# A change to a kernel

A Trainium2 kernel in raw Bass. Each change is traced through the code before it is run; then its result is given, and at the end why.

## The inputs

From the reference program:

~~~python
D_MODEL = 1024
BATCH = 1
SEQ = 256
DEPTH = 2
GRID_W = 64
QBLOCK = 128
NORM_EPS = 1e-6
ROPE_THETA = 10000.0
NEG_INF = -1e30
MLA_HEADS = 8
MLA_Q_RANK = 384
MLA_KV_RANK = 256
MLA_NOPE = 64
MLA_ROPE = 32
MLA_V = 64
DIL_PAIRS = ((128, 1), (512, 4), (2048, 16))
DIL_HALF = 64
DIL_SLOTS = 4
DIL_GROUPS = len(DIL_PAIRS)
DIL_HEADS = DIL_SLOTS * DIL_GROUPS
DIL_HEAD_DIM = 64
GQA_HEADS = 16
GQA_KV_HEADS = 4
GQA_HEAD_DIM = 64
FFN_HIDDEN = -(-8 * D_MODEL // (3 * 256)) * 256
IN_A = MLA_Q_RANK + MLA_KV_RANK + MLA_ROPE
IN_B = 3 * DIL_HEADS * DIL_HEAD_DIM
MIX_IN = IN_A + IN_B
MIX_OUT = MLA_HEADS * MLA_V + DIL_SLOTS * DIL_HEAD_DIM
N_EVEN = (DEPTH + 1) // 2
N_ODD = DEPTH // 2
D_FF = 2816
FFN_RES_WEIGHT = 0.5
GM_WIDTH = 512
GM_GROUPS = 4
GM_CHUNK = 128
RET_HEADS = 4
RET_DK = 64
RET_DV = 128
RET_CHUNK = 128
NSA_HEADS = 8
NSA_KV = 2
NSA_REP = NSA_HEADS // NSA_KV
NSA_DH = 64
CMP_LEN = 32
CMP_STRIDE = 16
CMP_HIDDEN = 128
SLC_BLOCK = 64
N_SELECT = 16
WINDOW = 512
def setup_inputs(seed=0):
    out = dict(first_inputs(seed))
    for name, value in second_inputs(seed + 1).items():
        if name != "x":
            out[name + "_2"] = value
    return out
def setup_inputs(seed=0):
    import zlib
    import numpy as np
    out = dict(_drawn_inputs(seed))
    spreads = {}
    factors = {'mla_q_norm': 8.0,
     'mla_kv_norm': 5.252,
     'mix_norm_c': 5.724,
     'gqa_q_norm': 8.0,
     'gqa_k_norm': 8.0}
    for name, (base, spread) in spreads.items():
        noise = np.random.default_rng([zlib.crc32(name.encode()), seed]).standard_normal(out[name].shape)
        drawn = base * np.exp(spread * noise) if base else spread * noise
        out[name] = __import__('jax').numpy.asarray(drawn.astype(out[name].dtype))
    for name, factor in factors.items():
        out[name] = (out[name] * factor).astype(out[name].dtype)
    return out
~~~

## The kernel

This version passes the check below. Parts that the changes do not touch are left out, as marked.

~~~python
from contextlib import ExitStack
import concourse.bass as bass
import numpy as np
from concourse import mybir
F32 = mybir.dt.float32
F32R = mybir.dt.float32r
ALU = mybir.AluOpType
ACT = mybir.ActivationFunctionType
AX_X = mybir.AxisListType.X
P = 128
S = 256
D = 1024
M = S // P
KC = D // P
TILE = 2048
EPS = 1e-6
NEG = -1e30
H1, DK1, ROPE1 = 8, 96, 32
RQ, RKV = 384, 256
DG, DS = 3, 4
H2, G2 = 16, 4
FF = 2816
NF = FF // P
FFN_TILES = NF + NF // 2
FFN_ROUNDS = (NF // 2 - 3) // 2
LINKS = 73
POWERS_GQA = 6
POWERS = 7
SLOT_HEADS = (0, 2, 1, 3)
HN, NCMP = 8, 15
HR = 4
LAYERS = 2
class Plan:
    def __init__(self):
        self.tile, self.step, self.act, self.dve, self.tb = {}, {}, {}, {}, {}
        self.tiles = 0
        self.last_step = []
        self.drains = []
        self.copies = []
    def weights(self, name, drains, steps_per_tile=1):
        self.tile[name], self.step[name] = self.tiles, len(self.drains)
        for i, who in enumerate(drains):
            if i % steps_per_tile == 0:
                self.tiles += 1
                self.last_step.append(len(self.drains))
            self.last_step[-1] = len(self.drains)
            self.drains.append(who)
    def batches(self, name, who):
        self.tb[name] = len(self.copies)
        self.copies += who
def ffn_drains():
    return "DD" + "DD-" * (NF // 2 - 1) + "-"
# ... lines 53 to 77 left out
WIN_DRAINS = "DDAAAADDAAAADDDDA"
# ... lines 79 to 88 left out
TILES = PLAN1.tiles + LAYERS * PLAN2.tiles + 2
# ... lines 90 to 96 left out
        def base(a, b):
            return 0 if l is None else a + b * k
# ... lines 99 to 107 left out
    def later(self, pairs):
        out = Numbers(self.l)
        out.tile0_third = self.tile0_third + 2 * pairs
        out.step0 = self.step0 + 6 * pairs
        out.dve0 = self.dve0 + 4 * pairs
        return out
    def slot(self, tile):
        return (self.tile0_slot + tile) % 3
    def landed(self, tile):
        return 16 * (self.tile0_third + (self.tile0_slot + tile) // 3 + 1)
    def tile_no(self, tile):
        return 3 * self.tile0_third + self.tile0_slot + tile
    def last_step(self, tile):
        if tile < 0:
            return tile
        return self.plan.last_step[tile] if tile < self.plan.tiles else len(self.plan.drains) + tile - self.plan.tiles
    def drained(self, step, who):
        n = "".join(self.plan.drains)[:max(step, 0)].count(who)
        return (self.act0 if who == "A" else self.dve0) + n
    def copied(self, tb, who):
        other = "D" if who == "A" else "A"
        copies = self.plan.copies
        if tb < 0:
            return (self.tb_act0 if who == "A" else self.tb_dve0) + tb
        return (self.tb_act0 if who == "A" else self.tb_dve0) + sum(c != other for c in copies[:tb])
    def bank(self, tb):
        return 6 + (self.tb0_parity + tb) % 2
    def quarters(self, stage):
        order = ((0, 0), (0, 1), (1, 0), (1, 1)) if stage in ("n0", "n2") else ((0, 0), (1, 0), (0, 1), (1, 1))
        tb = self.plan.tb[stage]
        return [(tb + j, m, q, self.bank(tb + q) if m == 0 else 2 + q) for j, (m, q) in enumerate(order)]
AG_MLA, AG_DIL, AG_GQA, AG_NSA = 0, 4, 10, 18
# ... lines 140 to 142 left out
    def rope(pos, dim):
        freqs = (f32(10000.0) ** (-np.arange(0, dim, 2, dtype=f32) / f32(dim))).astype(f32)
        ang = (pos.astype(f32)[:, None] * freqs[None, :]).astype(f32)
        return np.cos(ang).astype(f32), np.sin(ang).astype(f32)
    def halves(a):
        return np.swapaxes(a.reshape(M, P, *a.shape[1:]), 0, 1)
# ... lines 149 to 184 left out
def build(nc, stream, xin, misc, dilb, second, gains, mlag, small, rows, out):
    ctx = ExitStack()
    with ctx:
        base = [16896]
        def gain_no(n):
            return n if type(n) is int and n < 5 else n - 1
        def at(name, off, cols, dt=F32, shape=None):
            t = nc.alloc_sbuf_tensor_at(name, [P, cols], dt, offset=base[0] + off)
            a = t[:, :]
            if shape:
                names = "abcdef"[:len(shape)]
                a = a.rearrange(f"p ({' '.join(names)}) -> p {' '.join(names)}", **dict(zip(names, shape)))
            return a
        K = 1024
        ctx.enter_context(nc.sbuf_tensor("fence", [P, 207 * 256], F32))
# ... lines 200 to 207 left out
        CM = 108 * K
# ... lines 209 to 215 left out
        def little(name, cols, shape=None):
            a = at(name, off[0], cols, F32, shape)
            off[0] += -(-cols * 4 // 32) * 32
            assert off[0] <= 111 * K
            return a
# ... lines 221 to 232 left out
        A = 111 * K
# ... lines 234 to 283 left out
        cbias = tab2[:, 3072:3312].rearrange("p (m h n) -> p m h n", m=M, h=HN)
# ... lines 285 to 299 left out
        nq = at("nq", A + 47 * K, 4 * S, shape=(4, S))
# ... lines 301 to 321 left out
        kcs = at("kcs", L2 + 736, NCMP)
# ... lines 323 to 325 left out
        pb = [ctx.enter_context(nc.psum_tensor(f"bank{i}", [P, 512], F32))[:, :] for i in range(8)]
        def sem(name):
            return ctx.enter_context(nc.semaphore(name))
# ... lines 329 to 387 left out
        cs_done = sem("cs_done")
# ... lines 389 to 403 left out
        def rows3(t, kc, w):
            return t[:, 0:kc * w].rearrange("p (k n) -> p k n", k=kc)
        def bank2(i):
            return pb[i].rearrange("p (a n) -> p a n", a=2)
        def pt_part(g, b):
            if g["nk"] == P:
                return g["pt"][:, :, 0, :]
            return g["pt"][:, 2 * b:2 * b + 2, :, :].rearrange("p h k q -> p (h k) q")
        def mla_groups():
            out = []
            for m in range(M):
                for q in range(2):
                    i = len(out)
                    hs = [4 * q + h for h in range(4)]
                    out.append(dict(
                        q=[mqT[0:DK1, h, m * P:m * P + P] for h in hs], k=[mkT[0:DK1, h, :] for h in hs],
                        v=lambda h, kt, q=q: mkv[:, kt, 4 * q + h, 64:128], nk=S, p=P0[i % 2], pt=PT0[i % 2],
                        scale=DK1 ** -0.5, bias=None, out=ocat[:, m, 256 * q:256 * q + 256].rearrange("p (h d) -> p h d", h=4)))
            return out
# ... lines 423 to 435 left out
        def gqa_groups():
            out = []
            for m in range(M):
                for g in range(G2):
                    i = len(out)
                    r = slice(64 * (g % 2), 64 * (g % 2) + 64)
                    c = 512 * (g // 2) + 64 * (g % 2)
                    o = go[:, m, 512 * (g // 2):512 * (g // 2) + 512].rearrange("p (h b d) -> p h b d", h=4, b=2)[:, :, g % 2, :]
# ... lines 444 to 448 left out
        def nsa_groups():
            out = []
            for m in range(M):
                for br in range(2):
                    for g in range(2):
                        i = len(out)
                        r = slice(64 * g, 64 * g + 64)
                        nk_ = P * (m + 1)
                        out.append(dict(
                            q=[nq[r, h, m * P:m * P + P] for h in range(4)], k=[nk[r, br, 0:nk_]] * 4,
                            v=lambda h, kt, g=g, br=br: nv[:, kt, P * br + 64 * g:P * br + 64 * g + 64], nk=nk_,
                            p=P2[i % 2], pt=PT2[i % 2], scale=1.0, bias=nbias[:, 4 * g:4 * g + 4, P * (1 - m):2 * P],
# ... lines 461 to 483 left out
        def _(pool):
# ... lines 485 to 488 left out
            def power(n, src=ms, dst=rstd, e=half, at_=0):
                pool.wait_ge(ms_ready, powers[0] + 1)
                c = slice(at_, at_ + n)
                pool.tensor_tensor(dst[:, c], src[:, c], e[:, c], ALU.pow).then_inc(rstd_ready, 1)
                powers[0] = powers[0] + 1
            def halves_power():
                power(1)
                power(1, at_=1)
            def one(a, i):
                return a[bass.ds(i, 1)].rearrange("a p n -> (a p) n")
            def next_gain(i):
                pool.wait_ge(y_ready, 4 * i)
                pool.dma_start(gbc, one(gains, i)).then_inc(gain_in, 16)
# ... lines 502 to 550 left out
            with nc.gpsimd.Fori(0, LAYERS) as l:
# ... lines 552 to 563 left out
                B = Numbers(l)
                pool.wait_ge(lay_in, 64 * (l + 1))
                pool.wait_ge(ro_used, l + 1)
                for j, op in enumerate((ALU.mult, ALU.add)):
                    for m in range(M):
                        c = slice(1024 + 512 * j, 1536 + 512 * j)
                        pool.tensor_tensor(rnorm[:, m, :], rnorm[:, m, :], lng[:, c], op).then_inc(pool_link, 1)
                    pool.wait_ge(pool_link, 4 * l + 2 * j + 2)
                pool.wait_ge(drain_act, B.drained(B.plan.step["win"] + 12, "A"))
                pool.tensor_tensor(rg, rg, rnorm, ALU.mult).then_inc(yb_ready, 1)
                for j in range(4):
                    pool.wait_ge(drain_dve, B.drained(B.plan.step["branch"] + 4 + j + 1, "D"))
                    c = slice(2 * j, 2 * j + 2)
                    pool.tensor_tensor(mix[:, c, :], mix[:, c, :], gates[:, 8 + 2 * j:10 + 2 * j, :], ALU.add).then_inc(mix_pool, 1)
                power(2)
# ... lines 579 to 581 left out
        def _(pe):
            def three(o, a, b, first, last):
                pe.matmul(o, a[1], b[0], start=first, stop=False)
                pe.matmul(o, a[0], b[1], start=False, stop=False)
                return pe.matmul(o, a[0], b[0], start=False, stop=last)
            def tile_split(B, tile):
                n = B.tile_no(tile) + 1
                pe.wait_ge(hi_made, n)
                pe.wait_ge(lo_made, n)
            def bank_free(B, step, first):
                for s, who in ((drain_act, "A"), (drain_dve, "D")):
                    n = B.drained(step if first else step - 1, who)
                    if type(n) is not int or n > 0:
                        pe.wait_ge(s, n)
            def features(B, tile, kc, w, c0, act, o, late=None):
                s = B.slot(tile)
                hi, lo = rows3(whi[s], kc, w), rows3(wlo[s], kc, w)
                for c in range(2):
                    for k in range(kc):
                        if late and c == 0 and k == kc // 2:
                            late()
                        cols = slice(c0 + c * P, c0 + c * P + P)
                        last = three(o[:, c, :], (hi[:, k, cols], lo[:, k, cols]), (act[0][:, k, :], act[1][:, k, :]),
                                     k == 0, k == kc - 1)
                return last
            def tokens(B, tile, kc, w, c0, n, act, o, late=None):
                s = B.slot(tile)
                hi, lo = rows3(whi[s], kc, w), rows3(wlo[s], kc, w)
                for m in range(M):
                    for k in range(kc):
                        if late and (m, k) == late[0]:
                            late[1]()
                        t = slice(m * P, m * P + P)
                        last = three(o[:, m, 0:n], (act[0][:, k, t], act[1][:, k, t]), (hi[:, k, c0:c0 + n], lo[:, k, c0:c0 + n]),
                                     k == 0, k == kc - 1)
                return last
            def copied(B, n):
                for s, who in ((tb_act, "A"), (tb_dve, "D")):
                    pe.wait_ge(s, B.copied(n, who))
            def bank_used(B, tb):
                n = B.tb0 + tb
                if type(n) is not int or n >= 2:
                    copied(B, tb - 1)
            def batch(B, tb, blocks, rows=P, bank=None):
                if bank is None:
                    bank_used(B, tb)
                o = pb[B.bank(tb) if bank is None else bank]
                for i, b in enumerate(blocks):
                    last = pe.transpose(o[0:rows, i * P:i * P + P], b, ident)
                last.then_inc(tb_done, 1)
            def keep_warm(n, bank):
                for _ in range(n):
                    pe.matmul(pb[bank][:, 0:P], ident, ident, start=True, stop=True)
            def norm_T(B, stage, n, halves=range(M)):
                for tb, m, q, bank in B.quarters(stage):
# ... lines 637 to 648 left out
            def dense(B, stage, i, kind, kc=8, w=256, c0=0, n=256, act=(yh, yl), per_tile=1, bank=None, alone=False, late=None, follows=False):
                tile, step = B.plan.tile[stage] + i // per_tile, B.plan.step[stage] + i
                tile_split(B, tile)
                bank_free(B, step, (i == 0 and not follows) or alone)
                o = bank2(i % 2 if bank is None else bank)
                if kind == "F":
                    last = features(B, tile, kc, w, c0, act, o, late)
                else:
                    last = tokens(B, tile, kc, w, c0, n, act, o, late)
                last.then_inc(step_done, 1)
            def ffn(B, stage, f, norm_stage):
                t0 = B.plan.tile[stage]
                t0_batches = B.plan.tb[norm_stage]
                up_banks = ((0, 1), (6, 7))
                def up(B, tile, bank, first=False, late=None):
# ... lines 664 to 667 left out
                    for c in range(2):
                        o = bank2(up_banks[bank][c])
                        for k in range(8):
                            if late and c == 0 and k == 4:
                                late()
                            cols = slice(c * P, c * P + P)
                            if k:
                                pe.matmul(o[:, 0, :], lo[:, k, cols], yh[:, k, :], start=False, stop=False, skip_group_check=True)
                            last = pe.matmul(o, hi[:, k, cols], ysp[:, :, k, :], start=k == 0, stop=k == 7)
                            if k == 0:
                                pe.matmul(o[:, 0, :], lo[:, k, cols], yh[:, k, :], start=False, stop=False, skip_group_check=True)
                    last.then_inc(step_done, 1)
                def down(B, chunks, i, tile):
                    tile_split(B, t0 + tile)
# ... lines 682 to 685 left out
                    for j in range(4):
                        m, n = j // 2, j % 2
                        t, c = slice(m * P, m * P + P), slice(n * 512, n * 512 + 512)
                        for k in range(2):
                            last = three(pb[2 + j], (hh[i % 2][:, k, t], hl[i % 2][:, k, t]), (hi[:, k, c], lo[:, k, c]),
                                         i == 0 and k == 0, ends and k == 1)
                        if ends and j < 3:
                            last.then_inc(acc_done, 1)
                    last.then_inc(step_done, 1)
                def pair(B, chunks, i):
                    up(B, 3 * i - 1, 0)
                    up(B, 3 * i, 1)
                    down(B, chunks, i - 1, 3 * i + 1)
                copied(B, t0_batches + 2)
                up(B, 0, 0, True, lambda: copied(B, t0_batches + 4))
                up(B, 1, 1)
                pair(B, NF * f, 1)
# ... lines 703 to 707 left out
            def attention(B, stage, groups, ag0, extra=None):
# ... lines 709 to 713 left out
                for i in range(n + 2):
                    if i < n:
# ... lines 716 to 718 left out
                        for h in range(4):
                            o = pb[2 + 2 * (i % 2) + h // 2][:, (h % 2) * S:(h % 2) * S + g["nk"]]
                            last = pe.matmul(o, g["q"][h], g["k"][h], start=True, stop=True)
                        last.then_inc(sc_done, 1)
                    if extra:
                        extra(i)
                    elif i == 1:
                        keep_warm(7, 1)
                    if 1 <= i <= n:
# ... lines 728 to 730 left out
                        for b in range(nt):
                            hs = range(4) if nt == 1 else (2 * b, 2 * b + 1)
                            batch(B, tb + b, [g["p"][:, h, kt * P:kt * P + P] for h in hs for kt in range(nt)])
                    if i >= 2:
                        g, a, tb = groups[i - 2], ag0 + i - 2, first_tb[i - 2]
# ... lines 736 to 741 left out
                        for h in range(4):
                            o = pb[1][:, h * 64:h * 64 + 64]
                            for kt in range(nt):
                                last = pe.matmul(o, g["pt"][:, h, kt, :], g["v"](h, kt), start=kt == 0, stop=kt == nt - 1)
                        last.then_inc(o_done, 1)
            def square(B, tb, src, kc, n_blocks):
                for b in range(n_blocks // 4):
                    batch(B, tb + b, [src(m, 2 * b + k) for k in range(2) for m in range(M)])
            B = N1
# ... lines 751 to 755 left out
            def second_half():
                norm_T(B, "n0", 0, (1,))
                copied(B, 4)
            def latents_T():
                pe.wait_ge(src_ready, 1)
                batch(B, tb, [zA[:, 0, k * P:k * P + P] for k in range(3)])
                batch(B, tb + 1, [zA[:, 1, k * P:k * P + P] for k in range(3)])
                batch(B, tb + 2, [zA[:, m, RQ + k * P:RQ + k * P + P] for k in range(2) for m in range(M)])
# ... lines 764 to 797 left out
            def turned_T(u):
                pe.wait_ge(gr_dve, u + 1)
                pe.wait_ge(gr_pool, u + 1)
                c = 8 if u == 0 else 2 * (u - 1)
                batch(B, tb + u, [gr[:, m, (c + k) * P:(c + k) * P + P] for k in range(2) for m in range(M)])
# ... lines 803 to 822 left out
            def layer(l):
                B = Numbers(l)
# ... lines 825 to 831 left out
                for i in range(17):
                    dense(B, "win", i, kinds[i], n=24 if i == 16 else 256, late=(lambda: copied(B, plan.tb["n5"] + 4)) if i == 0 else None)
                    if i == 3:
                        pe.wait_ge(blk_ready, l + 1)
                        keep_warm(1, 2)
                        for kv in range(2):
                            for lp in range(16):
                                last = pe.matmul(pb[2][0:30, kv * P:kv * P + P], blk[:, kv, lp, :, :].rearrange("p g n -> p (g n)"),
                                                 cw1[:, kv, lp, :], start=lp == 0, stop=lp == 15)
                        last.then_inc(hid_done, 1)
                    if i == 5:
                        pe.wait_ge(hid_act, l + 1)
                        keep_warm(1, 5)
                        for kv in range(2):
                            last = pe.transpose(pb[5][:, kv * 30:kv * 30 + 30], hidT[0:30, kv, :], ident[0:30, 0:30])
                        last.then_inc(hidt_done, 1)
                    if i == 7:
                        pe.wait_ge(hidx_ready, l + 1)
                        for g in range(2):
                            pe.matmul(pb[3][64 * g:64 * g + 64, 0:NCMP], cw2[:, 0, :], hid[:, 0, g * NCMP:g * NCMP + NCMP], start=True, stop=True)
                        pe.matmul(pb[4][0:120, 0:64], hidx.rearrange("p g r n -> p (g r n)"), cw2[:, 1, :], start=True, stop=True).then_inc(kc_done, 1)
                pe.wait_ge(gm_ready, l + 1)
                pe.wait_ge(kc_ready, l + 1)
                for m in range(M):
                    for g in range(4):
                        last = pe.matmul(pb[4 + m][:, g * P:g * P + P], gmws[:, g, :], vA[:, m, g * P:g * P + P], start=True, stop=True)
                last.then_inc(gm_done, 1)
                pe.wait_ge(drain_dve, B.drained(plan.step["win"] + 8, "D"))
                pe.wait_ge(drain_act, B.drained(plan.step["win"] + 10, "A"))
                for h in range(HR + 1):
                    if h < HR:
                        r = slice(64 * (h % 2), 64 * (h % 2) + 64)
                        if h >= 2:
                            pe.wait_ge(rs_ready, HR * l + h - 1)
                        pe.matmul(pb[2 + h % 2][:, 0:S], rqk[r, 2 + h // 2, 0:P], rqk[r, h // 2, :], start=True, stop=True)
                        pe.matmul(pb[2 + h % 2][:, S:S + P], rqk[r, 2 + h // 2, P:S], rqk[r, h // 2, P:S], start=True, stop=True).then_inc(rs_done, 1)
                    if h >= 1:
                        g = h - 1
                        if g == 0:
                            pe.wait_ge(ya_ready, l + 1)
                        pe.wait_ge(rs_ready, HR * l + g + 1)
                        c = slice(g * P, g * P + P)
                        pe.matmul(pb[4][:, c], rs[g % 2][:, 0:P], rv[:, 0, c], start=True, stop=True)
                        pe.matmul(pb[5][:, c], rs[g % 2][:, P:S], rv[:, 0, c], start=True, stop=False)
                        pe.matmul(pb[5][:, c], rs[g % 2][:, S:S + P], rv[:, 1, c], start=False, stop=True).then_inc(ro_done, 1)
                for m in range(M):
                    for g in range(2):
                        for h in range(4 * g, 4 * g + 4):
                            r = slice(64 * g, 64 * g + 64)
                            last = pe.matmul(pb[2 + m][:, h * NCMP:h * NCMP + NCMP], nq[r, h % 4, m * P:m * P + P], kcs[r, :], start=True, stop=True)
                        last.then_inc(cs_done, 1)
                        if g == 0:
                            pe.wait_ge(cs_done, 4 * l + 2 * m + 1)
                dense(B, "gates", 0, "F", bank=0)
                tb = plan.tb["cmp"]
                for m in range(M):
                    pe.wait_ge(ce_ready, M * l + m + 1)
                    batch(B, tb + m, [P2[0][:, m, 0:120]], 120)
                dense(B, "gates", 1, "F", bank=0, alone=True)
                square(B, plan.tb["ya"], lambda m, k: uA[:, m, k * P:k * P + P], 4, 8)
                pe.wait_ge(ro_used, l + 1)
                for m in range(M):
                    copied(B, tb + m + 1)
                    pe.matmul(pb[4 + m], PT2[0][0:120, m, 0, :], bd[0:120, :, :].rearrange("p h d -> p (h d)"), start=True, stop=True).then_inc(co_done, 1)
                def gate_step(i):
                    dense(B, "gates", 2 + i, "F", bank=0, alone=True)
                    if i == 0:
                        pe.wait_ge(yc_ready, 3 * l + 2)
                attention(B, "nsa", nsa_groups(), AG_NSA + 8 * l, gate_step)
                tb = plan.tb["y"]
                pe.wait_ge(yb_ready, l + 1)
                square(B, tb, lambda m, k: rg[:, m, k * P:k * P + P], 4, 8)
                for i in range(12):
                    if i == 1:
                        pe.wait_ge(yc_ready, 3 * l + 3)
                        square(B, tb + 2, lambda m, k: vA[:, m, k * P:k * P + P], 4, 8)
                    if i in (4, 8):
                        copied(B, tb + i // 2)
                    dense(B, "branch", i, "F", kc=4, w=512, c0=256 * (i % 2), per_tile=2,
                          act=((aTh, aTl), (bTh, bTl), (cTh, cTl))[i // 4])
                pe.wait_ge(mix_ready, 4 * l + 3)
                for i in range(4):
                    dense(B, "wo", i, "T", follows=True,
                          late=((0, 6), lambda: pe.wait_ge(mix_ready, 4 * l + 4)) if i == 0 else None)
                norm_T(B, "n6", 7 + 3 * l)
                ffn(B, "fb", 3 + 2 * l, "n6")
            keep_warm(24, 0)
            with nc.tensor.Fori(0, LAYERS) as l:
                layer(l)
        @block.scalar
        def _(act):
            def split(B, tile):
                s = B.slot(tile)
                act.wait_ge(landed[s], B.landed(tile))
                if B.l is not None or tile >= 3:
                    act.wait_ge(step_done, B.step0 + B.last_step(tile - 3) + 1)
                act.activation(whi[s], raw[s], ACT.Copy).then_inc(hi_made, 1)
            def ahead(B, stage, i, per_tile=1):
                if i % per_tile == 0:
                    split(B, B.plan.tile[stage] + i // per_tile + 2)
            def load_table(func):
                act.activation(warm, half[:, 0:1], func)
            def stepped(B, stage, i):
                act.wait_ge(step_done, B.step0 + B.plan.step[stage] + i + 1)
            def hi_T(B, tb, dst, n=512, bank=None):
                act.wait_ge(tb_done, B.tb0 + tb + 1)
                src = pb[B.bank(tb) if bank is None else bank][:, 0:n]
                if len(dst.shape) == 3:
                    src = src.rearrange("p (a n) -> p a n", a=dst.shape[1])
                act.activation(dst, src, ACT.Copy).then_inc(tb_act, 1)
            def plain_T(B, tb, dst, rows_=P):
                if B.plan.copies[tb] == "A":
                    act.wait_ge(tb_done, B.tb0 + tb + 1)
                    act.activation(dst, pb[B.bank(tb)][0:rows_].rearrange("p (a n) -> p a n", a=dst.shape[1]), ACT.Copy).then_inc(tb_act, 1)
            def sumsq(n, of_norm=False, parts=range(4)):
                for j in parts:
                    if of_norm:
                        act.wait_ge(y_ready, 4 * n - 3 + j)
                    elif type(n) is int and n == 0:
                        act.wait_ge(x_in[j // 2], 16)
                    else:
                        act.wait_ge(x_ready, 4 * n - 3 + j)
                    c = slice(512 * (j % 2), 512 * (j % 2) + 512)
                    act.activation(y[:, j // 2, c], x[:, j // 2, c], ACT.Square, scale=D ** -0.5,
                                   accum_out=ss[:, j // 2, j % 2:j % 2 + 1]).then_inc(ss_act, 1)
            def out_steps(B, stage):
                ahead(B, stage, 0)
                for i in range(4):
                    if i < 3:
                        ahead(B, stage, i + 1)
                    act.wait_ge(drain_dve, B.drained(B.plan.step[stage] + i + 1, "D"))
                    c = slice(256 * i, 256 * i + 256)
                    act.activation(y[:, 0, c], x[:, 0, c], ACT.Square, scale=D ** -0.5, accum_out=ss[:, 0, i:i + 1]).then_inc(ss_act, 1)
            def norm_T(B, stage, halves=range(M)):
                for tb, m, q, bank in B.quarters(stage):
                    if m in halves:
                        hi_T(B, tb, yh[:, 4 * q:4 * q + 4, m * P:m * P + P], bank=bank)
            def square_T(B, tb, n, dst):
                for b in range(n):
                    hi_T(B, tb + b, dst[:, 2 * b:2 * b + 2, :])
            def ffn(B, stage, f):
                def silu(B, chunks, j, tile):
                    ahead(B, stage, tile)
                    if type(tile) is int and tile == 0:
                        load_table(ACT.Silu)
                    act.wait_ge(gate_made, chunks + j + 1)
                    act.activation(sg[j % 2], sg[j % 2], ACT.Silu).then_inc(silu_done, 1)
                def pair(B, chunks, i):
                    silu(B, chunks, 2 * i, 3 * i - 1)
                    silu(B, chunks, 2 * i + 1, 3 * i)
                    ahead(B, stage, 3 * i + 1)
# ... lines 983 to 990 left out
            def attention(B, stage, groups, ag0, extra=None, after=None):
# ... lines 992 to 996 left out
                for i in range(n + 1):
                    if extra:
                        extra(i)
                    if i < n:
# ... lines 1001 to 1006 left out
                        for h in range(4):
                            src = g["p"][:, h, 0:g["nk"]] if g["bias"] is not None else \
                                pb[2 + 2 * (i % 2) + h // 2][:, (h % 2) * S:(h % 2) * S + S]
                            d = g["den"][:, h:h + 1] if "den" in g else den[:, i % 4, h:h + 1]
                            last = act.activation(g["p"][:, h, 0:g["nk"]], src, ACT.Exp, bias=nmx[:, i % 2, h:h + 1],
                                                  scale=g["scale"], accum_out=d)
                        last.then_inc(p_ready, 1)
                    if after:
                        after(i)
# ... lines 1016 to 1022 left out
            B = N1
# ... lines 1024 to 1056 left out
            def group_weights(i):
                if i in (7, 10):
                    m = i // 10
                    act.wait_ge(wmx, m + 1)
                    w = wd[:, m].rearrange("p g s -> p (g s)")
                    act.activation(w, w, ACT.Exp).then_inc(wexp, 1)
# ... lines 1063 to 1070 left out
            def turned_T(u):
                plain_T(B, tb + u, gqT[:, 2 * u - 2:2 * u, :] if u else gkT)
# ... lines 1073 to 1092 left out
            sumsq(4)
            sumsq(5, True)
            def layer(l):
                B = Numbers(l)
# ... lines 1097 to 1126 left out
                def gate_drain(i):
                    stepped(B, "gates", i)
                    for c in range(2):
                        j = 2 * i + c
                        ins = act.activation(gates[:, j, :], bank2(0)[:, c, :], ACT.Tanh, bias=hmb[:, j:j + 1], scale=0.5)
                    ins.then_inc(drain_act, 1)
# ... lines 1133 to 1144 left out
                def mix_high(j):
                    act.wait_ge(mix_sum, 4 * l + j + 1)
                    act.activation(yh[:, 2 * j:2 * j + 2, :], mix[:, 2 * j:2 * j + 2, :], ACT.Copy, scale=0.5).then_inc(mixh_made, 1)
# ... lines 1148 to 1163 left out
        def _(dve):
# ... lines 1165 to 1167 left out
            def link(ins):
                links[1] = links[1] + 1
                counted[0] += 1
                ins.then_inc(links[0], 1)
                dve.wait_ge(links[0], links[1])
            def pause():
                dve.tensor_copy(idle, half[:, 0:1])
            def split(B, tile):
                s = B.slot(tile)
                dve.wait_ge(hi_made, B.tile_no(tile) + 1)
                dve.tensor_tensor(wlo[s], raw[s], whi[s].bitcast(F32), ALU.subtract).then_inc(lo_made, 1)
            def ahead(B, stage, i, per_tile=1):
                if i % per_tile == 0:
                    split(B, B.plan.tile[stage] + i // per_tile + 2)
            def stepped(B, stage, i):
                dve.wait_ge(step_done, B.step0 + B.plan.step[stage] + i + 1)
            def lo_T(B, tb, dst, hi, n=512, bank=None):
                dve.wait_ge(tb_act, B.copied(tb + 1, "A"))
                src = pb[B.bank(tb) if bank is None else bank][:, 0:n]
                if len(dst.shape) == 3:
                    src = src.rearrange("p (a n) -> p a n", a=dst.shape[1])
                dve.tensor_tensor(dst, src, hi.bitcast(F32), ALU.subtract).then_inc(tb_dve, 1)
            def plain_T(B, tb, dst, rows_=P):
                if B.plan.copies[tb] == "D":
                    dve.wait_ge(tb_done, B.tb0 + tb + 1)
                    dve.tensor_copy(dst, pb[B.bank(tb)][0:rows_].rearrange("p (a n) -> p a n", a=dst.shape[1])).then_inc(tb_dve, 1)
            def power(mean):
                mean.then_inc(ms_ready, 1)
                powers[0] = powers[0] + 1
                dve.wait_ge(rstd_ready, powers[0])
            def half_power(n, m):
                dve.wait_ge(ss_act, 4 * n + 2 * m + 2)
                power(dve.tensor_scalar(ms[:, m:m + 1], ss[:, m, 0:1], ss[:, m, 1:2], EPS, ALU.add, ALU.add))
            def normed(m, q, dst=y, gain=gbc):
                c = slice(512 * q, 512 * q + 512)
                dve.scalar_tensor_tensor(out=dst[:, m, c], in0=x[:, m, c], scalar=rstd[:, m:m + 1], in1=gain[:, c],
                                         op0=ALU.mult, op1=ALU.mult).then_inc(y_ready, 1)
            def norm(n, gain_sem, value, gain, halves=range(M)):
                for m in halves:
                    half_power(n, m)
                    dve.wait_ge(gain_sem, value)
                    for q in range(2):
                        normed(m, q, gain=gain)
            def norm_T(B, stage, halves=range(M)):
                for tb, m, q, bank in B.quarters(stage):
                    if m not in halves:
                        continue
                    sl = (slice(None), slice(4 * q, 4 * q + 4), slice(m * P, m * P + P))
                    lo_T(B, tb, yl[sl], yh[sl], bank=bank)
            def after_ffn_T(B, stage, first):
                norm_T(B, stage)
                split(B, B.plan.tile[first] + 1)
            def square_T(B, tb, n, lo, hi):
                for b in range(n):
                    lo_T(B, tb + b, lo[:, 2 * b:2 * b + 2, :], hi[:, 2 * b:2 * b + 2, :])
            def add_x(B, stage, bank_i, i):
                c = slice(256 * i, 256 * i + 256)
                dve.tensor_tensor(x[:, :, c], x[:, :, c], bank2(bank_i), ALU.add).then_inc(drain_dve, 1)
            def out_steps(B, stage, n):
                for i in range(4):
# ... lines 1228 to 1230 left out
                    dve.wait_ge(drain_dve, B.drained(B.plan.step[stage] + i + 1, "D"))
                    c = slice(256 * i, 256 * i + 256)
                    ins = dve.tensor_tensor_reduce(out=y[:, 1, c], in0=x[:, 1, c], in1=x[:, 1, c], scale=1.0 / D, scalar=0.0,
                                                   op0=ALU.mult, op1=ALU.add, accum_out=ss[:, 1, i:i + 1])
# ... lines 1235 to 1243 left out
            def ffn(B, stage, f, weight, n, dst=y):
# ... lines 1245 to 1259 left out
                def pair(B, chunks, i):
                    hidden(B, chunks, i, 2 * i, 3 * i - 1)
                    hidden(B, chunks, i, 2 * i + 1, 3 * i)
                    ahead(B, stage, 3 * i + 1)
# ... lines 1264 to 1270 left out
                def add(j):
                    m, c = j // 2, slice(512 * (j % 2), 512 * (j % 2) + 512)
                    if j < 3:
                        dve.wait_ge(acc_done, 3 * f + j + 1)
                    else:
                        stepped(B, stage, FFN_TILES - 1)
                    dve.scalar_tensor_tensor(out=x[:, m, c], in0=pb[2 + j], scalar=weight, in1=x[:, m, c],
                                             op0=ALU.mult, op1=ALU.add).then_inc(x_ready, 1)
# ... lines 1279 to 1289 left out
            def bc(a, n):
                return a.unsqueeze(len(a.shape)).broadcast_to(list(a.shape) + [n])
# ... lines 1292 to 1333 left out
            def normalize(g, i, o):
                link(dve.reciprocal(rec, den[:, i % 4, :]))
                dve.tensor_tensor(g["out"], o, bc(rec, 64), ALU.mult).then_inc(o_ready, 1)
            B = N1
# ... lines 1338 to 1369 left out
            for i in range(4, 12):
                if i == 11:
                    tb = B.plan.tb["cq"]
                    for m in range(M):
                        c = slice(m * P, m * P + P)
                        lo_T(B, tb + m, cqTl[:, :, c], cqTh[:, :, c], 384)
                    lo_T(B, tb + 2, kvTl, kvTh)
# ... lines 1377 to 1403 left out
            def weights_start(m):
                big = bigm[:, m, :]
                link(dve.tensor_tensor(big, mxd[:, m, 0, :], mxd[:, m, 1, :], ALU.max))
                link(dve.tensor_tensor(big, big, mxd[:, m, 2, :], ALU.max))
                dve.tensor_tensor(wd[:, m], mxd[:, m], big.unsqueeze(1).broadcast_to([P, DG, 4]), ALU.subtract).then_inc(wmx, 1)
            def weights(m):
                big = bigm[:, m, :]
                dve.wait_ge(wexp, m + 1)
                link(dve.tensor_tensor(dend[:, m], dend[:, m], wd[:, m], ALU.mult))
                link(dve.tensor_tensor(big, dend[:, m, 0, :], dend[:, m, 1, :], ALU.add))
                link(dve.tensor_tensor(big, big, dend[:, m, 2, :], ALU.add))
                link(dve.reciprocal(big, big))
                link(dve.tensor_tensor(wd[:, m], wd[:, m], big.unsqueeze(1).broadcast_to([P, DG, 4]), ALU.mult))
            def og4(m, g):
                return og[:, m, g, :, :].rearrange("p (b a) d -> p b a d", b=2)
# ... lines 1419 to 1448 left out
            def mean_squares(u):
                dve.wait_ge(drain_act, B.drained(B.plan.step["gqkv"] + u + 1, "A"))
                c = slice(8 * u, 8 * u + 8)
                link(dve.tensor_reduce(gms[:, c], gsq[u % 2].rearrange("p m (h d) -> p (m h) d", d=64), AX_X, ALU.add))
                dve.tensor_scalar(gms[:, c], gms[:, c], 1.0 / 64, EPS, ALU.mult, ALU.add).then_inc(ms_ready, 1)
                powers[0] = powers[0] + 1
            def turn(u):
                dve.wait_ge(gn_ready, u + 1)
                if u:
                    dve.wait_ge(gr_dve, u)
                xab = gn[u % 2].rearrange("p m (g x f) -> p m g x f", g=8, x=2)
                for x_ in range(2):
                    ins = dve.tensor_tensor(gtv[:, x_], xab[:, :, :, x_, :], gtab[u == 0][:, x_], ALU.mult)
                link(ins)
                c = 1024 if u == 0 else 256 * (u - 1)
                dve.tensor_tensor(gr[:, :, c:c + 256].rearrange("p m (g x f) -> p m g x f", g=8, x=2)[:, :, :, 0, :],
                                  gtv[:, 0], gtv[:, 1], ALU.subtract).then_inc(gr_dve, 1)
            tb = B.plan.tb["gqk"]
            def turned_T(u):
                plain_T(B, tb + u, gqT[:, 2 * u - 2:2 * u, :] if u else gkT)
# ... lines 1469 to 1490 left out
            def layer(l):
                B = Numbers(l)
# ... lines 1493 to 1500 left out
                for i in range(17):
                    ahead(B, "win", i)
                    o = bank2(i % 2)
                    if WIN_DRAINS[i] == "D":
# ... lines 1505 to 1511 left out
                        elif i in (12, 13):
                            ins = dve.tensor_scalar(nq[:, 2 * i - 24:2 * i - 22, :], o, 0.125, None, ALU.mult)
                        elif i == 14:
                            ins = dve.tensor_copy(nk, o)
# ... lines 1516 to 1518 left out
                    if i == 1:
                        dve.wait_ge(drain_dve, B.drained(w0 + 2, "D"))
                        for kv in range(2):
                            for g in range(2):
                                for par in range(2):
                                    r = slice(64 * par, 64 * par + 64)
                                    k3 = kvd[r, kv, g, :].rearrange("p (n l b) -> p l n b", l=8, b=2)[:, :, :, par]
                                    for hf in range(2):
                                        ins = dve.tensor_tensor(blk[r, kv, 8 * hf:8 * hf + 8, g, :], k3[:, :, hf:hf + NCMP],
                                                                bc(cpos[r, kv, 8 * hf:8 * hf + 8], NCMP), ALU.add)
                        ins.then_inc(blk_ready, 1)
                    if i == 5:
                        dve.wait_ge(drain_act, B.drained(w0 + 4, "A"))
                        for m in range(M):
                            ins = dve.bn_stats(st[:, m, :], vA[:, m, :])
                        link(ins)
                        pause()
                        for m in range(M):
                            ins = dve.bn_aggr(mv[:, m, :], st[:, m, :])
                        link(ins)
                        power(dve.tensor_scalar(ms[:, 0:2], mv[:, 0:2, 1], EPS, None, ALU.add))
                        for m in range(M):
                            ins = dve.tensor_scalar(vA[:, m, :], vA[:, m, :], mv[:, m, 0:1], rstd[:, m:m + 1], ALU.subtract, ALU.mult)
                        link(ins)
                        for c0, op in ((0, ALU.mult), (512, ALU.add)):
                            for m in range(M):
                                ins = dve.tensor_tensor(vA[:, m, :], vA[:, m, :], lng[:, c0:c0 + 512], op)
                            link(ins)
                        dve.tensor_tensor(gmws, gmws, trilT.unsqueeze(1).broadcast_to([P, 4, P]), ALU.mult).then_inc(gm_ready, 1)
                    if i == 6:
                        dve.wait_ge(hidt_done, l + 1)
                        dve.tensor_copy(hid[:, 0, :], pb[5][:, 0:30])
                        dve.tensor_copy(hidx, pb[5][:, 30:60].rearrange("p (g n) -> p g n", g=2).unsqueeze(2).broadcast_to([P, 2, 4, NCMP])).then_inc(hidx_ready, 1)
                    if i == 8:
                        dve.wait_ge(kc_done, l + 1)
                        dve.tensor_copy(kcs, pb[3][:, 0:NCMP])
                        dve.tensor_copy(bdrow, pb[4][0:120, 0:64]).then_inc(kc_ready, 1)
                dve.wait_ge(gm_done, l + 1)
                dve.wait_ge(drain_act, B.drained(w0 + 6, "A"))
                for m in range(M):
                    for g in range(4):
                        c = slice(g * P, g * P + P)
                        ins = dve.scalar_tensor_tensor(out=uA[:, m, c], in0=pb[4 + m][:, c], scalar=gmbs[:, g:g + 1], in1=uA[:, m, c],
                                                       op0=ALU.add, op1=ALU.mult)
                ins.then_inc(ya_ready, 1)
                for h in range(HR):
                    dve.wait_ge(rs_done, HR * l + h + 1)
                    if h >= 2:
                        dve.wait_ge(ro_done, HR * l + h - 1)
                    dve.tensor_tensor(rs[h % 2][:, 0:S], pb[2 + h % 2][:, 0:S], rdec[:, h, :], ALU.mult)
                    dve.tensor_tensor(rs[h % 2][:, S:S + P], pb[2 + h % 2][:, S:S + P], rdec[:, h, 0:P], ALU.mult).then_inc(rs_ready, 1)
                cden = st.rearrange("p a b -> p (a b)")[:, 0:16].rearrange("p (m h) -> p m h", m=M)
                cmx = st.rearrange("p a b -> p (a b)")[:, 16:32].rearrange("p (m h) -> p m h", m=M)
                cp = [P2[0][:, m, 0:120].rearrange("p (h n) -> p h n", h=HN) for m in range(M)]
                for m in range(M):
                    dve.wait_ge(cs_done, 4 * l + 2 * m + 2)
                    link(dve.tensor_tensor(cp[m], pb[2 + m][:, 0:120].rearrange("p (h n) -> p h n", h=HN), cbias[:, m], ALU.add))
                    link(dve.tensor_reduce(cmx[:, m, :], cp[m], AX_X, ALU.max))
                    link(dve.tensor_scalar(cmx[:, m, :], cmx[:, m, :], -1e29, None, ALU.max))
                    ins = dve.tensor_tensor(cp[m], cp[m], bc(cmx[:, m, :], NCMP), ALU.subtract)
                    ins.then_inc(cs_ready, 1)
                    if m == 0:
                        ahead(B, "gates", 0)
                dve.wait_ge(kc_ready, l + 1)
                dve.tensor_tensor(bd[0:120], bdrow.unsqueeze(1).broadcast_to([120, HN, 64]), bc(blockm[0:120, :], 64), ALU.mult)
                dve.wait_ge(cs_ready, M * (l + 1))
                for m in range(M):
                    for h in range(HR):
                        ins = dve.bn_stats(st[:, 4 * m + h, :], pb[4 + m][:, h * P:h * P + P])
                link(ins)
                pause()
                for j in range(8):
                    ins = dve.bn_aggr(mv[:, j, :], st[:, j, :])
                link(ins)
                power(dve.tensor_scalar(ms[:, 0:8], mv[:, :, 1], EPS, None, ALU.add))
                for m in range(M):
                    for h in range(HR):
                        j = 4 * m + h
                        ins = dve.tensor_scalar(rnorm[:, m, h * P:h * P + P], pb[4 + m][:, h * P:h * P + P], mv[:, j, 0:1], rstd[:, j:j + 1],
                                                ALU.subtract, ALU.mult)
                ins.then_inc(ro_used, 1)
                ahead(B, "gates", 1)
                dve.wait_ge(drain_act, B.drained(w0 + 17, "A"))
                ngf = ng.rearrange("p m g r b -> p (m g r b)")
                link(dve.tensor_scalar(ngf, ngf, 1.0, None, ALU.add))
                link(dve.reciprocal(ngf, ngf))
                tb = plan.tb["cmp"]
                dve.wait_ge(tb_done, B.tb0 + tb + 2)
                dve.tensor_copy(PT2[0][0:120, 1, 0, :], pb[B.bank(tb + 1)][0:120, 0:P]).then_inc(tb_dve, 1)
                for m in range(M):
                    dve.wait_ge(ce_ready, M * l + m + 1)
                    link(dve.tensor_reduce(cden[:, m, :], cp[m], AX_X, ALU.add))
                    link(dve.tensor_scalar(cden[:, m, :], cden[:, m, :], 1e-30, None, ALU.max))
                    link(dve.reciprocal(cden[:, m, :], cden[:, m, :]))
                    link(dve.tensor_tensor(cden[:, m, :].rearrange("p (g r) -> p g r", g=2), cden[:, m, :].rearrange("p (g r) -> p g r", g=2),
                                           ng[:, m, :, :, 0], ALU.mult))
                square_T(B, plan.tb["ya"], 2, aTl, aTh)
                for m in range(M):
                    dve.wait_ge(co_done, M * l + m + 1)
                    dve.tensor_tensor(vA[:, m, :].rearrange("p (h d) -> p h d", h=HN), pb[4 + m].rearrange("p (h d) -> p h d", h=HN),
                                      bc(cden[:, m, :], 64), ALU.mult).then_inc(yc_ready, 1)
                dve.wait_ge(yc_ready, 3 * l + 2)
                def gated(g, i, o):
                    link(dve.reciprocal(rec, den[:, i % 4, :]))
                    link(dve.tensor_tensor(rec, rec, g["gate"], ALU.mult))
                    link(dve.tensor_tensor(og2, o, bc(rec, 64), ALU.mult))
                    link(dve.tensor_tensor(g["out"], g["out"], og2, ALU.add))
                    dve.sem_inc(o_ready, 1)
# ... lines 1627 to 1632 left out
                def mix_low(j):
                    dve.wait_ge(mixh_made, 4 * l + j + 1)
                    c = slice(2 * j, 2 * j + 2)
                    dve.scalar_tensor_tensor(out=yl[:, c, :], in0=mix[:, c, :], scalar=0.5, in1=yh[:, c, :].bitcast(F32),
                                             op0=ALU.mult, op1=ALU.subtract).then_inc(mix_ready, 1)
                for i in range(12):
# ... lines 1639 to 1647 left out
                    j = i % 4
                    c, gs = slice(2 * j, 2 * j + 2), gates[:, 2 * i:2 * i + 2, :]
                    if i < 4:
                        dve.scalar_tensor_tensor(out=mix[:, c, :], in0=gs, scalar=1.0, in1=bank2(i % 2), op0=ALU.add, op1=ALU.mult).then_inc(drain_dve, 1)
# ... lines 1652 to 1677 left out
def weight_tile(parts, k_rows):
    w = np.concatenate(parts, 1)
    kc = k_rows // P
    t = w.reshape(kc, P, -1).transpose(1, 0, 2).reshape(P, -1)
    out = np.zeros((P, TILE), w.dtype)
    out[:, :t.shape[1]] = t
    return out
def weight_stream(a):
    tiles = []
    def cols(w, starts, n=256):
        for c in starts:
            tiles.append(weight_tile([w[:, c:c + n]], w.shape[0]))
    def ffn(w1, w2):
        def up(j):
            tiles.append(weight_tile([w1[:, P * j:P * j + P], w1[:, FF + P * j:FF + P * j + P]], D))
        def down(i):
            tiles.append(weight_tile([w2[2 * P * i:2 * P * i + 2 * P]], 2 * P))
        up(0)
        up(1)
        for i in range(1, NF // 2):
            up(2 * i)
            up(2 * i + 1)
            down(i - 1)
        down(NF // 2 - 1)
# ... lines 1702 to 1720 left out
        def part(c, n=64):
            return w[:, c:c + n]
# ... lines 1723 to 1740 left out
def everywhere(v):
    return np.ascontiguousarray(np.broadcast_to(v.reshape(1, -1), (P, v.size)))
def layer_small(a, l):
    ws = a["gm_ws_2"][l].transpose(2, 0, 1).reshape(P, -1)
    bs = a["gm_bs_2"][l].T
    w2 = a["cmp_w2_2"][l].transpose(1, 0, 2).reshape(P, -1)
    pos = a["cmp_pos_2"][l].reshape(2, 16, P).transpose(2, 0, 1).reshape(P, -1)
    w1 = a["cmp_w1_2"][l].reshape(2, 16, P, P).transpose(2, 0, 1, 3).reshape(P, -1)
    mb = a["b_merge_gate_2"][l].reshape(24, P).T
    return np.concatenate([ws, bs, w2, pos, mb, w1], 1)
def kernel(**inputs):
# ... lines 1752 to 1770 left out
    d = {k: nc.dram_tensor(k, v.shape, F32, kind="ExternalInput").ap() for k, v in arrays.items()}
    out = nc.dram_tensor("out", (P, M, D), F32, kind="ExternalOutput").ap()
# ... lines 1773 to 1776 left out
~~~

## The check

Each version is built for the chip and then run in the instruction-level simulator with its race detector on. The run must end, and the outputs must be finite and agree with the reference within bounds. A version can fail by a data race, a semaphore race, a deadlock, NaN or inf, wrong values, a read of memory that it has not written, or a refusal by the build. The simulator fills memory that was never written with NaN and refuses most reads of bytes that still belong to an earlier tile. The race detector takes semaphore waits and drains, with what follows from them, as order. Queue order serves between TensorE's matmuls and transposes, except in the row-tile case below; on another engine it does not order a compute instruction's write after an earlier compute instruction's read, whatever the distance. It also counts as data races, when nothing orders them, two engines on one PSUM bank and 32-partition quadrant, reads included; two matmuls from different row tiles of one tiling mode into one bank and quadrant; and two Pool instructions in which different Q7 cores both read or both write the same 16 partitions, the cores being counted from each operand's start partition. A wait on an engine's compute instruction covers its earlier compute instructions. Most reads of SBUF or PSUM bytes last written under another tensor's name are refused, padding included.

## Change 1, to the kernel above

~~~diff
--- before.py
+++ after.py
@@ -875,13 +875,11 @@
                         pe.matmul(pb[5][:, c], rs[g % 2][:, P:S], rv[:, 0, c], start=True, stop=False)
                         pe.matmul(pb[5][:, c], rs[g % 2][:, S:S + P], rv[:, 1, c], start=False, stop=True).then_inc(ro_done, 1)
                 for m in range(M):
-                    for g in range(2):
-                        for h in range(4 * g, 4 * g + 4):
-                            r = slice(64 * g, 64 * g + 64)
-                            last = pe.matmul(pb[2 + m][:, h * NCMP:h * NCMP + NCMP], nq[r, h % 4, m * P:m * P + P], kcs[r, :], start=True, stop=True)
-                        last.then_inc(cs_done, 1)
-                        if g == 0:
-                            pe.wait_ge(cs_done, 4 * l + 2 * m + 1)
+                    for h in range(4):
+                        for g in range(2):
+                            r, c = slice(64 * g, 64 * g + 64), (4 * m + h) * NCMP
+                            last = pe.matmul(pb[2 + g][:, c:c + NCMP], nq[r, h, m * P:m * P + P], kcs[r, :], start=True, stop=True)
+                    last.then_inc(cs_done, 1)
                 dense(B, "gates", 0, "F", bank=0)
                 tb = plan.tb["cmp"]
                 for m in range(M):
@@ -1571,8 +1569,11 @@
                 cmx = st.rearrange("p a b -> p (a b)")[:, 16:32].rearrange("p (m h) -> p m h", m=M)
                 cp = [P2[0][:, m, 0:120].rearrange("p (h n) -> p h n", h=HN) for m in range(M)]
                 for m in range(M):
-                    dve.wait_ge(cs_done, 4 * l + 2 * m + 2)
-                    link(dve.tensor_tensor(cp[m], pb[2 + m][:, 0:120].rearrange("p (h n) -> p h n", h=HN), cbias[:, m], ALU.add))
+                    dve.wait_ge(cs_done, M * (l + 1))
+                    for g in range(2):
+                        hs = slice(4 * g, 4 * g + 4)
+                        ins = dve.tensor_tensor(cp[m][:, hs, :], pb[2 + g][:, 60 * m:60 * m + 60].rearrange("p (h n) -> p h n", h=4), cbias[:, m, hs, :], ALU.add)
+                    link(ins)
                     link(dve.tensor_reduce(cmx[:, m, :], cp[m], AX_X, ALU.max))
                     link(dve.tensor_scalar(cmx[:, m, :], cmx[:, m, :], -1e29, None, ALU.max))
                     ins = dve.tensor_tensor(cp[m], cp[m], bc(cmx[:, m, :], NCMP), ALU.subtract)
~~~

### Trace

1. Hunks in order.
- PE `layer`: the compressed-score matmuls change loop order to m, h, g. The output moves from `pb[2 + m]` column `h * NCMP` to `pb[2 + g]` column `(4 * m + h) * NCMP`. `cs_done` gets one increment per m, and the PE wait on `cs_done` between the g halves goes.
- DVE `layer`: the wait becomes `M * (l + 1)`. The single add from `pb[2 + m]` becomes two adds, from bank 2 and bank 3, into the two halves of `cp[m]`, followed by one `link`.

2. Does the column map agree? Writer, m=0, h=0: g=0 writes bank 2 columns 0:15 and g=1 writes bank 3 columns 0:15. At m=0, h=3 the columns are 45:60. At m=1, h=0 they are 60:75, and at m=1, h=3 they are 105:120. The reader takes `60 * m:60 * m + 60` of `pb[2 + g]` as 4 by 15, so m=1 reads 60:120. It places them in heads `4 * g` to `4 * g + 3`. Before, head h used `nq[r, h % 4]` with `r` from g = h // 4; now `nq[r, h]` with h in 0..3 is stored as head 4g+h. Query, key and bias (`cbias[:, m, hs, :]`) match head by head. The shapes are [128,4,15] on all three operands, and every column read has been written.

3. Is the removed wait still needed? `r` is partitions 0:64 for g=0 and 64:128 for g=1, which are two row tiles. The Trainium skill (PSUM page) says that TensorE writes from different row tiles into one bank and quadrant collide. Before, both g values wrote `pb[2 + m]`, hence the wait. Now row tile 0 writes only bank 2 and row tile 64 only bank 3, for all eight pairs (m, h). No pair meets in one bank, so the hazard that the wait covered is gone.

4. Row tiles against neighbours on PE. The retention scores before it use `r = slice(64 * (h % 2), ...)` into `pb[2 + h % 2]`: row tile 0 in bank 2, row tile 64 in bank 3. This is the same assignment, so a matmul still in flight from h=3 (bank 3, row tile 64) meets only row tile 64 there. The `ro` matmuls go to banks 4 and 5. Afterwards `dense(B, "gates", 0, "F", bank=0)` uses bank 0.

The next printed use of banks 2 and 3 is the `nsa` scores, where i=0 is g=0, row tile 0, and its h=2,3 go to bank 3, last written by row tile 64. Before that PE passes `pe.wait_ge(ce_ready, M * l + m + 1)` for both m. The ACT line that increments `ce_ready` is left out. A printed chain also exists: `pe.wait_ge(ro_used, l + 1)` is met by a DVE instruction issued after DVE passed its `cs_done` wait, and the `cs_done` value there stands for all sixteen matmuls. Ordered.

5. PE writing banks 2 and 3 against earlier DVE reads. At h=4 of the retention loop g is 3, and PE executes `pe.wait_ge(rs_ready, HR * l + g + 1)`, that is 4 for l=0 and 8 for l=1. The DVE increment sits on the second `rs` multiply of h=3, which covers the h=2 reads of bank 2 and the h=3 reads of bank 3. m=0 now writes bank 3 earlier than before; the same wait covers it. The compression output in `pb[3]` was read by DVE before `kc_ready`, and PE waited for that; the hidden product in `pb[2]` was followed by `pe.wait_ge(hid_act, l + 1)`.

6. DVE reads against PE writes. Could DVE at m=0 read bank 2 while PE writes its m=1 columns? Layer 0: PE increments `cs_done` to 1 after m=0 and to 2 after m=1. DVE waits for `M * (l + 1)` = 2 before the first read. Layer 1: the values are 3 and 4, and the wait is for 4. The last matmul is g=1, h=3 of m=1; the TensorE page says that matmuls complete in program order, so bank 2 is finished as well. The second DVE wait, for m=1, has the same value and passes at once. No collision.

7. Could the earlier DVE start produce a cycle? DVE at m=0 now needs PE's m=1 matmuls. Between m=0 and m=1 PE has no wait left. Its inputs `nq` and `kcs` precede the loop: `kcs` by `pe.wait_ge(kc_ready, l + 1)`, and `nq` from DVE win steps 12 and 13, issued before the `rs` multiplies whose `rs_ready` PE waited for. `ahead(B, "gates", 0)` comes after DVE's m=0 work and on PE is needed only by the later `dense`. No cycle.

8. Semaphore use. All `cs_done` increments are on PE in order, two per layer, and the waits printed are only DVE's. PE's layer 1 increments cannot meet layer 0's wait wrongly, since PE then waits on `ro_used`, a DVE increment after that wait. Some ACT and Pool lines of `layer` are left out; whether one waits on `cs_done` is not visible and is not guessed at.

9. The two new DVE adds. Each has one PSUM input and one SBUF input, within the PSUM page's limit of one PSUM tensor. Both write fp32 to SBUF at disjoint ranges of `P2[0][:, m, 0:120]`, elements 0:60 and 60:120. `link(ins)` increments on the second and waits; a wait on an instruction covers its earlier ones, so `tensor_reduce` reads both halves complete. There is still one `link` for the pair, three per m, so `counted[0]` stays in step with `LINKS`. All operands start at partition 0.

10. Other readers at that time. DVE reads bank 3 at m=0 while PE may be in bank 0 for gates 0. ACT's `gate_drain` reads `bank2(0)`, bank 0. Its exponentials for `cmp` work on SBUF `P2[0]`, since PE transposes from there, and DVE's per-m `cs_ready` increment remains on the final subtraction of that m. ACT at m=0 and DVE at m=1 touch different m slices, as before.

11. Accumulation bits. Each matmul is `start=True, stop=True` with a single contraction, so clearing a bank's bits leaves the earlier columns' data, as the PSUM page states. No open group lives in bank 2 or 3 at that point; the `ro` groups are in banks 4 and 5. Names: `c` and `r` are rebound locally before use, and later uses set their own.

12. Weighing. The riskiest new access is the row-tile 0 and row-tile 64 pair issued back to back with no wait. It is closed by `pb[2 + g]`, which gives each row tile its own bank; DVE's read of both banks is closed by `dve.wait_ge(cs_done, M * (l + 1))`. The residue is an unseen wait on `cs_done`. The forecast is a pass.

Verdict before the run: it passes the check (chance of passing: 93 in 100).

### Result

The version passed the check. It also gave the right result on a Trainium2 chip.

## Why change 1 passed

A near version failed with a data race:

~~~text
PsumBankConflict: PSUM bank conflict (core 0): DVE READ(bank2) and the earlier PE WRITE(bank2) both use PSUM bank 2, partitions 0-31, and nothing orders them: the earlier instruction is PE instruction #5760 and engine DVE is only synchronized with PE instructions through #5753.
Prior Instruction I-5625 :  PE Matmult out=[dt.float32@bank2_set+105:[[512, 128], [1, 15]]] in=[dt.float32@kcs_168_set:[[15, 64], [1, 15]], dt.float32@nq_144_set+896:[[1024, 64], [1, 128]]] start_tensor_calc=True stop_tensor_calc=True tile_size=(64, 128) tile_position=(0, 0) 
[cut]
~~~

From that version to this one:

~~~diff
--- before.py
+++ after.py
@@ -1570,5 +1570,5 @@
                 cp = [P2[0][:, m, 0:120].rearrange("p (h n) -> p h n", h=HN) for m in range(M)]
                 for m in range(M):
-                    dve.wait_ge(cs_done, M * l + m + 1)
+                    dve.wait_ge(cs_done, M * (l + 1))
                     for g in range(2):
                         hs = slice(4 * g, 4 * g + 4)
~~~

The weakest point is DVE reading a bank that PE is still filling. Each bank now holds one g for both m: `pb[2 + g]` takes m=0 in columns 0:60 and m=1 in 60:120. PE has no wait between its m=0 and m=1 matmuls, so DVE must see all sixteen done before its first read. `dve.wait_ge(cs_done, M * (l + 1))` asks for 2, then 4, which only the last m=1 increment meets.

The near version waited for `M * l + m + 1`, which for m=0 is met by the m=0 increment alone. Its message names a DVE read of bank 2 against a PE write at `bank2_set+105`, with `nq_144_set+896`: column 105 = (4 + 3) * 15, so m=1, h=3, g=0. DVE was synchronized only through #5753, and the write is #5760, the seventh of the eight m=1 matmuls if #5753 is the last of m=0. Columns differ, but the rule is per bank and 32-partition quadrant, as the message and the Trainium skill's PSUM page both say.

Removing the PE wait is sound because row tile 0 writes only bank 2 and row tile 64 only bank 3. The PSUM page makes a shared bank the hazard between row tiles. `rs_ready` guards both banks against earlier DVE reads.

The trace in hindsight. Step 6 decided it: it asked whether DVE could read bank 2 during the m=1 writes and closed that with `M * (l + 1)`, the line the near version lacked. Step 3 rightly closed the row-tile risk.

Step 7 is false in "the earlier DVE start": the first add formerly needed only the m=0 matmuls (value 2 of four in layer 0), and now needs the m=1 ones too, so the PE instruction it depends on comes later in PE's order, not earlier. Its no-cycle finding stands.

Steps 4, 8 and 10 touched left-out ACT or Pool lines; step 4 supplied a printed chain through `ro_used`, while step 10 partly inferred where the exponentials work. The pass settles, for the checker and in that chip run's result, the doubt about an unseen `cs_done` wait.

To carry over. When matmul outputs are regrouped so that one PSUM bank serves several loop trips, and PE does not wait for the reader between them, check that the reader's first wait covers the last write to that bank, not only to the columns read; and when a wait between row tiles goes, check that each row tile keeps its own bank, or that another wait or a drain orders them.
